# A change to a kernel

A Trainium2 kernel in raw Bass. Each change is traced through the code before it is run; then its result is given, and at the end why.

## The inputs

From the reference program:

~~~python
D_MODEL = 1024
BATCH = 1
SEQ = 256
DEPTH = 2
CTX_LEN = 256
GRID_W = 64
POOL_GROUPS = 4
POOL_WINDOWS = (2, 4, 8, 16)
POOL_GROUP_DIM = 64
POOL_WIDTH = POOL_GROUPS * POOL_GROUP_DIM
NA_HEADS = 4
NA_HEAD_DIM = 64
NA_WIDTH = NA_HEADS * NA_HEAD_DIM
NA_WIN_ROWS = 8
NA_WIN_COLS = 16
NA_QCOLS = 16
NA_KCOLS = NA_QCOLS + NA_WIN_COLS
SGU_GROUPS = 4
SGU_GROUP_DIM = 64
SGU_WIDTH = SGU_GROUPS * SGU_GROUP_DIM
SGU_CHUNK = 128
MLA_HEADS = 4
MLA_Q_RANK = 256
MLA_KV_RANK = 128
MLA_NOPE_DIM = 64
MLA_ROPE_DIM = 32
MLA_V_DIM = 64
MLA_WIDTH = MLA_HEADS * MLA_V_DIM
MLA_SCALE = (MLA_NOPE_DIM + MLA_ROPE_DIM) ** -0.5
ROPE_BASE = 10000.0
ATTN_Q_BLOCK = 128
MIX_WIDTH = POOL_WIDTH + NA_WIDTH + SGU_WIDTH + MLA_WIDTH
IN_A = POOL_WIDTH
IN_B = 3 * NA_WIDTH
IN_C = 2 * SGU_WIDTH
IN_D = MLA_Q_RANK + MLA_KV_RANK + MLA_ROPE_DIM
OFF_B = IN_A
OFF_C = OFF_B + IN_B
OFF_D = OFF_C + IN_C
IN_WIDTH = OFF_D + IN_D
N_EXPERTS = 16
N_EXPERT_GROUPS = 4
TOP_K = 2
D_EXPERT = 256
~~~

The reference program's inputs, by name, type and shape:

~~~text
x: float32 [1, 256, 1024]
c: float32 [1, 1024]
ctx: float32 [1, 256, 1024]
c_ctx: float32 [1024]
ada_w: float32 [2, 1024, 6144]
ada_b: float32 [2, 6144]
norm1_g: float32 [2, 1024]
norm2_g: float32 [2, 1024]
w_in: float32 [2, 1024, 1952]
w_out: float32 [2, 1024, 1024]
pool_w: float32 [2, 4, 64, 64]
pool_s: float32 [2, 256]
na_rpb: float32 [2, 4, 15, 31]
sgu_norm_g: float32 [2, 256]
sgu_w: float32 [2, 4, 128, 128]
sgu_b: float32 [2, 4, 128]
mla_q_norm_g: float32 [2, 256]
mla_w_uq: float32 [2, 256, 384]
mla_kv_norm_g: float32 [2, 128]
mla_w_ukv: float32 [2, 128, 512]
router_w: float32 [1024, 16]
router_b: float32 [16]
moe_w_gate: float32 [2, 16, 1024, 256]
moe_w_up: float32 [2, 16, 1024, 256]
moe_w_down: float32 [2, 16, 256, 1024]
final_g: float32 [1024]
~~~

## The kernel

This version passes the check below. Parts that the changes do not touch are left out, as marked.

~~~python
from contextlib import ExitStack
import numpy as np
import concourse.bass as bass
from concourse import mybir
F32 = mybir.dt.float32
F32R = mybir.dt.float32r
ALU = mybir.AluOpType
ACT = mybir.ActivationFunctionType
AX = mybir.AxisListType
P = 128
D = 1024
KC = D // P
S = 256
T = 2 * S
DEPTH = 2
GRID = 64
ROWS = S // GRID
IN_W = 1952
HEADS = 4
E = 16
FE = 256
SLOTS = P
# ... lines 23 to 29 left out
PAD = 8
PW = S + 2 * PAD
BW = 256
N_ADA, N_WIN, N_WOUT = 24, 8, 4
N_MOE = 3 * E
PER_LAYER = N_ADA + N_WIN + N_WOUT + N_MOE
SPLIT_PER_LAYER = PER_LAYER - N_ADA
ROUNDS = [T // SLOTS if l < DEPTH - 1 else S // SLOTS for l in range(DEPTH)]
RAW = 6
EARLY = 2
HL = 3
# ... lines 41 to 76 left out
        half, ch = g % 2, g // 2
# ... lines 78 to 82 left out
    for part in range(2 * P // ROPE):
        for half in range(2):
# ... lines 85 to 90 left out
def build(nc, a, out):
    with ExitStack() as ctx:
        def sem(name):
            return ctx.enter_context(nc.semaphore(name))
# ... lines 95 to 113 left out
        raw = [sb(f"raw{i}", [P, KC, BW]) for i in range(RAW)]
        ring_at = at[0]
        w_hi = [sb(f"w_hi{i}", [P, KC, BW], F32R) for i in range(HL)]
        w_lo = [sb(f"w_lo{i}", [P, KC, BW], F32R) for i in range(HL)]
# ... lines 118 to 137 left out
        G = Region(small_at, at[0] - small_at)
        xg_hi = G.sb("xg_hi", [P, KC, 2 * SLOTS], F32R)
        xg_lo = G.sb("xg_lo", [P, KC, 2 * SLOTS], F32R)
# ... lines 141 to 178 left out
        I = Region(area_at + 4096, area_size - 4096)
        x_tok = [I.sb(f"x_tok{t}", [P, D]) for t in range(4)]
        M = Region(area_at, area_size)
        y_sb = [M.sb(f"y_sb{i}", [P, D]) for i in range(2)]
        onehot = M.sb("onehot", [P, 4, 2 * SLOTS], F32R)
        hid_g = M.sb("hid_g", [P, FE])
        hid_m = M.sb("hid_m", [P, FE])
# ... lines 186 to 213 left out
        pair_hi = [xg_hi, nc.alloc_sbuf_tensor_at("pair_hi", [P, KC, 2 * SLOTS], F32R, offset=h_at + 2 * KC * T)]
        pair_lo = [xg_lo, nc.alloc_sbuf_tensor_at("pair_lo", [P, KC, 2 * SLOTS], F32R, offset=h_at + 6 * KC * T)]
        ada_first = [nc.alloc_sbuf_tensor_at(f"ada_first{i}", [P, KC, BW], F32, offset=h_at + 4 * KC * BW * i) for i in range(2)]
        h_tok = [nc.alloc_sbuf_tensor_at(f"h_tok{i}", [P, 4, D], F32R, offset=h_at + 4 * KC * T * i) for i in range(2)]
# ... lines 218 to 230 left out
        sq_tok = nc.alloc_sbuf_tensor_at("sq_tok", [P, 4, 512], F32, offset=area_at + 8192)
        y_tok = nc.alloc_sbuf_tensor_at("y_tok", [P, 2, D], F32, offset=ring_at)
        ident = const[:, C_ID:C_ID + P]
        ones = const[:, C_ONE:C_ONE + P]
# ... lines 235 to 240 stand in the diff
        s_bcast = sem("s_bcast")
        s_small, s_zero = sem("s_small"), sem("s_zero")
        s_vt, s_vec, s_cact, s_czero = sem("s_vt"), sem("s_vec"), sem("s_cact"), sem("s_czero")
        s_xt, s_xev = sem("s_xt"), sem("s_xev")
        s_rw, w_half, n_acc = sem("s_rw"), sem("w_half"), sem("n_acc")
        part_hi = sem("part_hi")
        split_hi, split_lo, used = sem("split_hi"), sem("split_lo"), sem("used")
        ada_mm, m_row, m_turn, s_mod = sem("ada_mm"), sem("m_row"), sem("m_turn"), sem("s_mod")
        NORMS = 2 * DEPTH + 1
        n_sqa, n_sqd, n_sum, n_root, n_rstd, n_bc, n_x, n_hi, n_lo = (sem(n) for n in (
            "n_sqa", "n_sqd", "n_sum", "n_root", "n_rstd", "n_bc", "n_x", "n_hi", "n_lo"))
        n_sqc, n_suc, n_squ, n_suu = sem("n_sqc"), sem("n_suc"), sem("n_squ"), sem("n_suu")
        n_fold, n_tile = sem("n_fold"), sem("n_tile")
        q_first = sem("q_first")
        n_h = [sem(f"n_h{i}") for i in range(2 * DEPTH)]
        d_half = sem("d_half")
        chain_d, chain_p = sem("chain_d"), sem("chain_p")
        s_swap, s_pads, s_wg, s_bias, s_pool = (sem(n) for n in ("s_swap", "s_pads", "s_wg", "s_bias", "s_pool"))
        proj_ea, proj_ed = sem("proj_ea"), sem("proj_ed")
        s_wt, s_wte = sem("s_wt"), sem("s_wte")
        s_lsum, s_lroot, s_lrstd, s_lbc, s_low = (sem(n) for n in ("s_lsum", "s_lroot", "s_lrstd", "s_lbc", "s_low"))
        s_up, s_qe, s_ke, s_ve, s_rot = (sem(n) for n in ("s_up", "s_qe", "s_ke", "s_ve", "s_rot"))
        s_gv, s_groot, s_gn, s_mix, s_go = (sem(n) for n in ("s_gv", "s_groot", "s_gn", "s_mix", "s_go"))
        t_sc, t_mx, t_ex, t_rc, t_na, t_nb, t_tr, t_pa, t_pd, t_pv, t_o = (sem(n) for n in (
            "t_sc", "t_mx", "t_ex", "t_rc", "t_na", "t_nb", "t_tr", "t_pa", "t_pd", "t_pv", "t_o"))
        m_ps, m_hi, m_lo, o_ev = sem("m_ps"), sem("m_hi"), sem("m_lo"), sem("o_ev")
        r_cs, r_ce, r_lt, r_le, r_lg, r_sc, r_sg, s_placed, s_se = (sem(n) for n in (
            "r_cs", "r_ce", "r_lt", "r_le", "r_lg", "r_sc", "r_sg", "s_placed", "s_se"))
        s_const2, s_sel, s_pos, s_more, q_tok, q_ta, q_td = (sem(n) for n in (
            "s_const2", "s_sel", "s_pos", "s_more", "q_tok", "q_ta", "q_td"))
        q_p, g_hi, g_lo, x_hi, x_lo, q_s, q_m, q_t, q_th, q_tl, q_ya, q_yd = (sem(n) for n in (
            "q_p", "g_hi", "g_lo", "x_hi", "x_lo", "q_s", "q_m", "q_t", "q_th", "q_tl", "q_ya", "q_yd"))
        q_out = [sem("q_out_even"), sem("q_out_odd")]
        q_row, q_c, q_ct, x_moe = sem("q_row"), sem("q_c"), sem("q_ct"), sem("x_moe")
        q_back = [sem(f"q_back{t}") for t in range(4)]
        s_ga = sem("s_ga")
        d_gp, d_gs, d_tp, d_ta, d_tb, d_yh, d_yl, d_c, d_f, d_x = (
            sem(n) for n in ("d_gp", "d_gs", "d_tp", "d_ta", "d_tb", "d_yh", "d_yl", "d_c", "d_f", "d_x"))
        f_y, f_bias, f_eva, f_evd, f_out = (sem(n) for n in ("f_y", "f_bias", "f_eva", "f_evd", "f_out"))
# ... lines 280 to 282 left out
        def blocks_before(l):
            return N_MOE * sum(n - 1 for n in ROUNDS[:l])
        def rounds_before(l):
            return sum(ROUNDS[:l])
        DENSE = E * rounds_before(DEPTH - 1)
        QUADS = N_ADA // 4
        def raw_of(l, r):
            n = raw_index(l, r)
            return ada_first[n - RAW] if RAW <= n < RAW + EARLY else raw[n % RAW]
        def landed(n):
            if RAW <= n < RAW + EARLY:
                return first_in[n - RAW], 16
            return loaded[n % RAW], 16 * (n // RAW + (n < RAW or n % RAW >= EARLY))
# ... lines 296 to 299 left out
        W_COLS = [6, 7, 5, 4, 0, 1, 2, 3]
# ... lines 301 to 304 left out
        IN_GAP, GAP_BANK = [9, 10], [0, 6]
# ... lines 306 to 361 left out
        MIX_BANK = {0: 0, 1: 1, 4: 7, 5: 2}
        MIX_PLACE = {0: 1, 1: 2, 4: 3, 5: 4}
        def mixed_by(l, c):
            kind, pair = ("na", c - 2) if c < 4 else ("mla", c - 6)
            return l * JOBS + max(i for i, job in enumerate(attention_jobs(l)) if job[0:2] == (kind, pair)) + 1
# ... lines 367 to 371 left out
        def nth(role, i, j):
            if isinstance(i, int):
                e = 2 * i + j
                if role < 2:
                    return 3 * e + role if e else 1 + role
                return min(3 * e + 5, N_MOE)
            return i * 6 + (3 * j + (role if role < 2 else 5))
        def raw_place(role, i, j):
            if isinstance(i, int):
                q = nth(role, i, j) - 1
                return q % RAW, q // RAW + 1
            q = 3 * j + (role if role < 2 else 5) - 1
            return q % RAW, i + (q // RAW + 1)
        def before(role, i, j):
            if isinstance(i, int) and 2 * i + j == 0:
                return 0
            return nth(role, i, j - 1)
        def round_start(l, k):
            m = rounds_before(l) + k
            r = N_ADA + N_WIN + N_WOUT
            s0 = split_index(l, r) + k * N_MOE
# ... lines 393 to 398 stand in the diff
            first = []
            def read_first():
                eng.wait_ge(s_more, l + 1)
                first.append(eng.value_load(more[0:1, 0:1], min_val=0, max_val=1))
            def one_more(k):
                finish(k - 1)
                one_round(k)
                if k + 1 < ROUNDS[l]:
                    last_or_more(k + 1, eng.value_load(more[0:1, k:k + 1], min_val=0, max_val=1))
                else:
                    finish(k)
                    rest(ROUNDS[l])
# ... lines 411 to 416 left out
            def from_round(k, again):
                with eng.If(again > 0):
# ... lines 419 to 421 left out
                    if k + 1 < ROUNDS[l]:
                        from_round(k + 1, eng.value_load(more[0:1, k:k + 1], min_val=0, max_val=1))
                with eng.Else():
                    skip(k, ROUNDS[l] - k)
# ... lines 426 to 430 left out
            if finish:
                finish(ROUNDS[l] - 1)
# ... lines 433 to 448 left out
        w_gate, w_up, w_down = a["moe_w_gate"], a["moe_w_up"], a["moe_w_down"]
        block = ctx.enter_context(nc.Block())
        @block.sync
        def _(sp):
            def free_slot(l, p):
                if p >= (RAW if l else 8):
                    bl, br = ORDER[l][p - RAW]
                    if br < N_ADA:
                        sp.wait_ge(ada_mm, bl * QUADS + br // 4 + 1)
                    else:
                        sp.wait_ge(split_hi, split_index(bl, br) + 1)
                        sp.wait_ge(split_lo, split_index(bl, br) + 1)
            def load_block(l, p):
                bl, r = ORDER[l][p]
                n = raw_index(bl, r)
                if r < N_ADA:
                    rows, cols = r % 4 * 2 * P, r // 4 * D
                    sp.dma_start(wide(raw_of(bl, r)),
                                 ada_w[bl][rows:rows + 2 * P, cols:cols + D].rearrange("(k p) n -> p k n", p=P)).then_inc(landed(n)[0], 16)
                    return
                if r < N_ADA + N_WIN:
                    src, c0 = w_in[bl], W_COLS[r - N_ADA] * BW
                    w = min(BW, IN_W - c0)
                else:
                    src, c0, w = w_out[bl], (r - N_ADA - N_WIN) * BW, BW
                sp.dma_start(raw_of(bl, r)[:, :, 0:w],
                             src[:, c0:c0 + w].rearrange("(k p) n -> p k n", p=P)).then_inc(loaded[n % RAW], 16)
            def small_loads(l):
                if l:
                    sp.wait_ge(used, split_index(l, N_ADA))
                else:
                    sp.dma_start(const[:, N_FIRST:N_CONST], a["const"][:, N_FIRST:N_CONST]).then_inc(s_const, 16)
                    sp.dma_start(rw_in[:, :, :], a["router_w"].rearrange("(k p) e -> p k e", p=P)).then_inc(s_bcast, 16)
                    sp.dma_start(rb_row[:, :], bass.AP(a["router_b"].tensor, 0, [[0, P], [1, E]])).then_inc(s_bcast, 16)
                sp.wait_ge(s_zero, l + 1)
                sp.wait_ge(m_turn, 9 if l else 2)
                pw = a["pool_w"]
                for half in range(2):
                    src = bass.AP(pw.tensor, (l * 4 + half) * 4096, [[64, 64], [8192, 2], [1, 64]])
                    sp.dma_start(pool_bd[64 * half:64 * half + 64, :, 64 * half:64 * half + 64], src).then_inc(s_small, 16)
                for c in range(2):
                    heads = a["mla_w_uq"][l][c * P:(c + 1) * P, :].rearrange("p (h m) -> p h m", m=QK)
                    for m0, m1 in ((0, NOPE), (NOPE, QK)):
                        sp.dma_start(w_uq[:, c, HEADS * m0:HEADS * m1].rearrange("p (h m) -> p h m", h=HEADS),
                                     heads[:, :, m0:m1]).then_inc(s_small, 16)
                sp.dma_start(w_ukv[:, :], a["mla_w_ukv"][l]).then_inc(s_small, 16)
                sp.dma_start(sgu_g[:, :], bass.AP(a["sgu_norm_g"].tensor, l * S, [[0, P], [1, S]])).then_inc(s_small, 16)
                sp.dma_start(sgu_w[:, :, :], a["sgu_w"][l].rearrange("g p q -> p g q")).then_inc(s_small, 16)
                rp = a["na_rpb"]
                for half in range(2):
                    src = bass.AP(rp.tensor, (2 * l + half) * HEADS * 6 * P, [[1, GRID], [P, HEADS * 6], [1, GRID]])
                    sp.dma_start(na_bias[64 * half:64 * half + 64, :, :, :].rearrange("p h r c -> p (h r) c"), src).then_inc(s_small, 16)
            for t in range(4):
                sp.dma_start(x_tok[t][:, :], a["x" if t < 2 else "ctx"][(t % 2) * P:(t % 2 + 1) * P, :]).then_inc(s_xin, 16)
            for p in range(RAW):
                load_block(0, p)
            for l in range(DEPTH):
                for p in range(RAW, len(ORDER[l])):
# ... lines 507 to 509 left out
                    if l and ORDER[l][p] == (l, 4 * (IN_GAP[1] % QUADS)):
                        sp.wait_ge(q_back[1], 32)
                    load_block(l, p)
                def one_round(k, l=l):
                    m, s0, n0 = round_start(l, k)
                    def load(role, i, j):
                        q, _ = raw_place(role, i, j)
                        if k == 0 and isinstance(i, int) and nth(role, i, j) <= RAW:
                            free_slot(l, len(ORDER[l]) + nth(role, i, j) - 1)
# ... lines 519 to 532 stand in the diff
                            load(1, i, j)
                        if e != 0:
                            load(2, i, j - 1)
                    steps(sp, step, 1, k)
                def from_round(k):
                    one_round(k)
                    if k + 1 < ROUNDS[l]:
                        if k == 0:
                            sp.wait_ge(s_more, l + 1)
                        again = sp.value_load(more[0:1, k:k + 1], min_val=0, max_val=1)
                        with sp.If(again > 0):
                            from_round(k + 1)
                        with sp.Else():
# ... lines 546 to 548 left out
                def next_layer(k):
                    m, s0, n0 = round_start(l, k)
                    if l + 1 == DEPTH:
                        sp.wait_ge(used, s0 - 1)
                        sp.dma_start(gain_row[:, :], bass.AP(a["vec1"].tensor, 2 * DEPTH * D, [[0, P], [1, D]])).then_inc(s_vecin, 16)
                        return
                    for q in range(RAW):
# ... lines 556 to 561 stand in the diff
                from_round(0)
            sp.wait_ge(f_eva, 1)
            sp.dma_start(out[0:P, 0:512], y_tok[:, 0, 0:512]).then_inc(f_out, 16)
            sp.wait_ge(f_evd, 1)
            sp.dma_start(out[0:P, 512:D], y_tok[:, 0, 512:D]).then_inc(f_out, 16)
            sp.wait_ge(f_out, 64)
        @block.gpsimd
        def _(pool):
# ... lines 570 to 574 left out
            def swap(l):
                n = raw_index(l, N_ADA + 1)
                pool.wait_ge(*landed(n))
                rk = raw[n % RAW]
                for half in range(2):
                    for part in range(2):
                        to, fr = 160 + 16 * part + 8 * half, 128 + 16 * part + 8 * (1 - half)
                        last = pool.tensor_copy(rk[:, :, to:to + 8], rk[:, :, fr:fr + 8])
                last.then_inc(s_swap, 1)
            def small_weights(l):
# ... lines 585 to 597 left out
                for c in range(2):
                    for half in range(2):
                        for part in range(2):
                            to, fr = 16 * part + 8 * half, 16 * part + 8 * (1 - half)
                            last = pool.tensor_copy(w_uqs[:, c, :, to:to + 8], w4[:, c, :, fr:fr + 8])
                last.then_inc(s_wg, 1)
                for h in range(HEADS):
                    last = pool.tensor_tensor(na_bias[:, h, :, :], na_bias[:, h, :, :],
# ... lines 606 to 609 left out
            for l in range(DEPTH):
# ... lines 611 to 626 left out
                for g, w in enumerate((win_a, win_b, win_a, win_b)):
                    ch, p0 = g // 2, 64 * (g % 2)
                    sl = w[p0:p0 + 64, ch, 0:ns, PAD:PAD + S]
# ... lines 630 to 672 left out
                def take_from(n):
                    for par in range(2):
                        pool.wait_ge(q_out[par], 16 * (E // 2) * (rounds_before(l) + n))
                    for t in range(2 * ns):
                        for i in range(2):
                            pool.indirect_dma_start(y_back[:, t, i, :], None, y_rows[0:n * E * SLOTS, :],
                                                    bass.IndirectOffsetOnAxis(ap=pick_row[:, t, i:i + 1], axis=0)).then_inc(q_back[t], 16)
# ... lines 680 to 682 left out
        def _(act):
# ... lines 684 to 686 left out
            def split(l, r):
                n, slot = raw_index(l, r), slot_of(r)
                act.wait_ge(*landed(n))
# ... lines 690 to 702 left out
                act.activation(w_hi[slot][:, :, 0:w], raw[n % RAW][:, :, 0:w], ACT.Copy).then_inc(split_hi, 1)
            def split_part(l, p):
# ... lines 705 to 710 left out
                if k == 0:
                    act.wait_ge(*landed(n))
# ... lines 713 to 715 left out
            def norm(i, width, which, l):
# ... lines 717 to 772 left out
                if which == 1:
                    act.wait_ge(r_sc, l + 1)
                    act.activation(score[:, 0:width // P, :], score[:, 0:width // P, :], ACT.Sigmoid).then_inc(r_sg, 1)
                    def high(k):
                        act.wait_ge(q_tok, l * KC + k + 1)
                        act.activation(h_tok[0][:, 0:width // P, k * P:(k + 1) * P],
                                       bank[TOK_BANK[k]][:, 0:width].rearrange("p (t d) -> p t d", d=P), ACT.Copy).then_inc(q_ta, 1)
# ... lines 780 to 821 left out
            for l in range(DEPTH):
# ... lines 823 to 925 left out
                for c in MIX_ORDER:
                    if c in MIX_BANK:
                        act.wait_ge(m_ps, 4 * l + MIX_PLACE[c])
                        src = bank[MIX_BANK[c]][:, 0:width]
                    else:
                        act.wait_ge(t_o, mixed_by(l, c))
                        src = o_feat[:, c, 0:width]
                    scale = vec[:, V_PS + 2 * l + c:V_PS + 2 * l + c + 1] if c < 2 else 1.0
                    act.activation(h_hi[:, c, 0:width], src, ACT.Identity if c < 2 else ACT.Copy, scale=scale).then_inc(m_hi, 1)
                act.dma_start(const2[:, :], a["const2"]).then_inc(s_const2, 16)
                def split_expert(l, k, role, i, j, last=False):
# ... lines 937 to 942 stand in the diff
                        act.wait_ge(used, done(l, N_ADA + N_WIN))
                    else:
                        act.wait_ge(used, before(role, i, j) + s0)
                    slot = 0 if last else role
                    act.activation(w_hi[slot][:, :, :], raw[q][:, :, :], ACT.Copy).then_inc(split_hi, 1)
# ... lines 948 to 952 left out
                def one_round(k, at_end=None, l=l):
# ... lines 954 to 959 left out
                    def y_store(i, j, y_rows_=y_rows.rearrange("(k e p) d -> k e p d", e=E, p=SLOTS)):
                        act.wait_ge(q_ya, 2 * i + (m * E + j + 1))
                        act.wait_ge(q_yd, 2 * i + (m * E + j + 1))
                        act.dma_start(y_rows_[k, bass.ds(2 * i + j, 1), :, :].rearrange("a p d -> p (a d)"),
                                      y_sb[j % 2][:, :]).then_inc(q_out[j % 2], 16)
                    def step(i, j, e):
                        if (e is None or e < E) and j % 2 == 0:
                            for half in range(2):
                                act.wait_ge(g_hi, 2 * i + (m * E + half + 1))
                                for b in range(2):
                                    ins = act.activation(xg_hi[:, 4 * half + 2 * b:4 * half + 2 * b + 2, :].rearrange("p k n -> p (k n)"),
                                                         bank[2 * half + b][:, :], ACT.Copy)
                                ins.then_inc(x_hi, 1)
# ... lines 973 to 989 left out
                        if e is None or e < E:
                            act.wait_ge(used, nth(1, i, j) + s0)
                            act.wait_ge(q_m, 2 * i + (m * E + j))
                            act.activation(hid_g[:, :], bank[4][:, 0:FE], ACT.Silu).then_inc(q_s, 1)
# ... lines 994 to 999 left out
                def skip(k, n, l=l):
# ... lines 1001 to 1003 left out
                    act.sem_inc(split_hi, N_MOE * n)
                    for sem_ in (x_hi, q_th, q_ya, q_s):
                        act.sem_inc(sem_, E * n)
                    for sem_ in q_out:
                        act.wait_ge(sem_, 16 * (E // 2) * m)
                        act.sem_inc(sem_, 16 * (E // 2) * n)
                def dense_round(k, at_end=None, l=l):
                    m, s0, n0 = round_start(l, k)
                    for e in range(E + 1):
                        if e == E - 1 and at_end:
                            at_end()
                        if e < 2:
                            for half in range(2):
                                act.wait_ge(g_hi, DENSE + 4 * k + 2 * e + half + 1)
# ... lines 1018 to 1020 left out
                                ins.then_inc(x_hi, 1)
# ... lines 1022 to 1028 left out
                        if e >= 1:
                            if e != E:
                                split_expert(l, k, 2, (e - 1) // 2, (e - 1) % 2)
                            act.wait_ge(q_t, DENSE + k * E + e)
# ... lines 1033 to 1039 left out
                        if e < E:
                            act.wait_ge(used, order(1, e) + s0)
                            act.wait_ge(q_m, DENSE + k * E + e)
                            act.activation(hid_g[:, :], bank[4][:, 0:FE], ACT.Silu).then_inc(q_s, 1)
# ... lines 1044 to 1065 left out
        def _(pe):
            def product(dst, w_hi_, w_lo_, x_hi_, x_lo_, first, last):
                pe.matmul(dst, w_hi_, x_hi_, start=first, stop=False)
                pe.matmul(dst, w_hi_, x_lo_, start=False, stop=False)
                return pe.matmul(dst, w_lo_, x_hi_, start=False, stop=last)
# ... lines 1071 to 1082 left out
            def modulate(q, dst):
                for k in range(KC):
                    l, j = quad(q)[k // 2]
                    if k % 2 == 0:
                        pe.wait_ge(*landed(raw_index(l, j)))
# ... lines 1088 to 1091 left out
            def turn(q, dst):
                pe.wait_ge(m_row, q + 1)
                rows = gap_row if q in IN_GAP else mod_row
# ... lines 1095 to 1150 left out
                                    start=(half == 0), stop=(half == 1))
                ins.then_inc(n_suu, 1)
            def tile_sum(t):
                pe.wait_ge(n_fold, t + 2)
                pe.matmul(bank[3][:, t:t + 1], fold_t[:, t, :], ones[:, 0:1], start=True, stop=True).then_inc(n_tile, 1)
# ... lines 1156 to 1161 stand in the diff
                    pe.wait_ge(d_x, KC * (k - 1) + c + 1)
                    for t in range(2):
                        ins = pe.transpose(tile_half(t, c // 4)[:, (c % 4) * P:(c % 4 + 1) * P], x_t[:, c, t * P:(t + 1) * P], ident)
                    ins.then_inc(f_y, 1)
            for l in range(DEPTH):
# ... lines 1167 to 1188 left out
                def by_feature(n, dst, c0, m, width, l=l):
                    s = W_SLOT[n]
                    for k in range(KC):
                        ins = product(dst[0:m, 0:width], w_hi[s][:, k, c0:c0 + m], w_lo[s][:, k, c0:c0 + m],
                                      h_hi[:, k, 0:width], h_lo[:, k, 0:width], k == 0, k == KC - 1)
                    return ins
                def by_token(n, dst, t, l=l):
                    s = W_SLOT[n]
                    for k in range(KC):
                        pe.matmul(dst, h_hi[:, k, t * P:(t + 1) * P], w_hi[s][:, k, :], start=(k == 0), stop=False)
                        pe.matmul(dst, h_hi[:, k, t * P:(t + 1) * P], w_lo[s][:, k, :], start=False, stop=False)
                        ins = pe.matmul(dst, h_lo[:, k, t * P:(t + 1) * P], w_hi[s][:, k, :], start=False, stop=(k == KC - 1))
                    return ins
                def up_q(part, dst, l=l):
                    for c in range(2):
                        ins = pe.matmul(dst[:, 0:width], w_uq[:, c, part * P:(part + 1) * P], q_low[:, c, 0:width], start=(c == 0), stop=(c == 1))
# ... lines 1205 to 1402 left out
                for b in range(N_WOUT):
# ... lines 1404 to 1406 left out
                    for c in range(2):
                        for n, k in enumerate(MIX_ORDER):
                            if b == 0 and c == 0:
                                pe.wait_ge(m_lo, l * KC + max(n + 1, 2))
                            ins = product(bank[2 * b + c][:, 0:width], w_hi[s][:, k, c * P:(c + 1) * P], w_lo[s][:, k, c * P:(c + 1) * P],
# ... lines 1412 to 1455 left out
                for k in range(KC):
# ... lines 1457 to 1459 left out
                    if k == 7:
                        pe.wait_ge(q_td, l * KC + 1)
                    for t in range(nt):
                        ins = pe.transpose(bank[TOK_BANK[k]][:, t * P:(t + 1) * P], nh[:, k % 2, t * P:(t + 1) * P], ident)
                    ins.then_inc(q_tok, 1)
                    if k == KC - 3:
                        positions()
                def wait_copies(part, half, l=l):
                    if part == 0:
                        pe.wait_ge(q_ta, l * KC + 4 * (half + 1))
                    else:
                        pe.wait_ge(q_td, l * KC + (8 if half else 6))
                def one_round(k, at_end=None, l=l, nt=nt):
                    m, s0, n0 = round_start(l, k)
                    def gather(i, part, first):
                        if part == 0:
                            pe.wait_ge(q_p, i + (m * (E // 2) + 1))
                        for half in range(2):
                            if first:
                                wait_copies(part, half)
                            if part == 1:
                                pe.wait_ge(x_hi, 2 * i + (m * E + half + 1))
# ... lines 1482 to 1488 stand in the diff
                        pe.wait_ge(split_lo, nth(2, i, j) + s0)
                        pe.wait_ge(q_tl, 2 * i + (m * E + j + 1))
                        if m or e != 0:
                            pe.wait_ge(q_ya, 2 * i + (m * E + j))
                            pe.wait_ge(q_yd, 2 * i + (m * E + j))
                        slot = 0 if e == E - 1 else 2
                        wh = w_hi[slot][:, :, :].rearrange("p (f k) n -> p f (k n)", f=2)
                        wl = w_lo[slot][:, :, :].rearrange("p (f k) n -> p f (k n)", f=2)
                        for n in range(2):
                            for f in range(2):
                                cs = slice(n * 512, (n + 1) * 512)
                                ins = product(bank[6 + n][:, :], ht_hi[j % 2][:, f, :], ht_lo[j % 2][:, f, :],
                                              wh[:, f, cs], wl[:, f, cs], f == 0, f == 1)
                        ins.then_inc(used, 1)
                    def step(i, j, e):
                        even = j % 2 == 0 and (e is None or e < E)
                        if even:
# ... lines 1506 to 1508 left out
                        if even:
# ... lines 1510 to 1516 left out
                                ins = pe.transpose(bank[5][:, f * P:(f + 1) * P], hid_m[:, f * P:(f + 1) * P], ident)
                            ins.then_inc(q_t, 1)
                        if e is None or e < E:
                            for role in range(2):
# ... lines 1521 to 1533 stand in the diff
                    m, s0, n0 = round_start(l, k)
                    pe.wait_ge(used, s0)
                    pe.sem_inc(used, N_MOE * n)
                    for sem_ in (g_hi, g_lo, q_t):
                        pe.sem_inc(sem_, E * n)
                def dense_round(k, at_end=None, l=l, nt=nt):
                    m, s0, n0 = round_start(l, k)
                    def gather(i, part):
                        for half in range(2):
                            if k == 0 and i == 0:
                                wait_copies(part, half)
                            if part == 1:
                                pe.wait_ge(x_hi, DENSE + 4 * k + 2 * i + half + 1)
                            elif i == 1:
                                pe.wait_ge(x_lo, DENSE + 4 * k + half + 1)
# ... lines 1549 to 1555 stand in the diff
                    pe.wait_ge(q_p, DENSE // 2 + k + 1)
                    if k:
                        pe.wait_ge(d_x, KC * k)
                    for e in range(E + 1):
                        if e == E - 1 and at_end:
# ... lines 1561 to 1582 left out
                        if e >= 1:
                            pe.wait_ge(q_m, DENSE + k * E + e)
                            if e == 1:
                                pe.wait_ge(d_gs, k + 1)
                            else:
                                pe.wait_ge(q_th, DENSE + k * E + e - 1)
                                pe.wait_ge(q_tl, DENSE + k * E + e - 1)
                            for f in range(2):
                                ins = pe.transpose(bank[5][:, f * P:(f + 1) * P], hid_m[:, f * P:(f + 1) * P], ident)
                            ins.then_inc(q_t, 1)
                        if e < E:
                            for role in range(2):
# ... lines 1595 to 1607 stand in the diff
                    pe.wait_ge(split_lo, order(2, e) + s0)
                    pe.wait_ge(q_tl, DENSE + k * E + e + 1)
                    if e == 0:
                        pe.wait_ge(d_ta, k + 1)
                        pe.wait_ge(d_tb, k + 1)
# ... lines 1613 to 1615 left out
                    wh = w_hi[slot][:, :, :].rearrange("p (f k) n -> p f (k n)", f=2)
                    wl = w_lo[slot][:, :, :].rearrange("p (f k) n -> p f (k n)", f=2)
                    for n in range(2):
                        for f in range(2):
                            cs = slice(n * 512, (n + 1) * 512)
                            ins = product(bank[6 + n][:, :], ht_hi[e % 2][:, f, :], ht_lo[e % 2][:, f, :], wh[:, f, cs], wl[:, f, cs],
# ... lines 1622 to 1625 left out
                def dense_combine(g, k):
                    for c in range(KC):
                        dst = bank[c // 2][:, (c % 2) * S:(c % 2 + 1) * S]
                        pe.wait_ge(d_yh, 8 * k + 2 * g + c // 4 + 1)
                        if c == 0 and g == 0:
                            pe.wait_ge(x_lo, DENSE + 4 * k + 4)
# ... lines 1632 to 1647 left out
        @block.vector
        def _(dve):
# ... lines 1650 to 1654 left out
            def split(l, r):
# ... lines 1656 to 1659 left out
                dve.tensor_tensor(w_lo[slot][:, :, 0:w], raw[n % RAW][:, :, 0:w], w_hi[slot][:, :, 0:w].bitcast(F32),
# ... lines 1661 to 1672 left out
            def take_rows(q, src):
# ... lines 1674 to 1676 left out
                rows = gap_row if q in IN_GAP else mod_row
                dve.tensor_copy(rows[:, q % 2, :], src[:, 0:BW]).then_inc(m_row, 1)
# ... lines 1679 to 1759 left out
            for l in range(DEPTH):
# ... lines 1761 to 1876 left out
                def low_mix(c):
# ... lines 1878 to 1884 left out
                    else:
                        src = bank[MIX_BANK[c]][:, 0:width] if c in MIX_BANK else o_feat[:, c, 0:width]
# ... lines 1887 to 1922 left out
                def add_gated(dc, src, gate, signal):
                    for s in range(ns):
                        sl = slice(s * S, (s + 1) * S)
# ... lines 1926 to 1928 left out
                def split_expert(l, k, role, i, j, last=False):
                    m, s0, n0 = round_start(l, k)
                    q, _ = raw_place(role, i, j)
                    dve.wait_ge(split_hi, nth(role, i, j) + s0)
                    slot = 0 if last else role
                    dve.tensor_tensor(w_lo[slot][:, :, :], raw[q][:, :, :], w_hi[slot][:, :, :].bitcast(F32), ALU.subtract).then_inc(split_lo, 1)
# ... lines 1935 to 1965 left out
                def low(k):
                    dve.wait_ge(q_ta, l * KC + k + 1)
                    dve.tensor_tensor(h_tok[1][:, 0:nt, k * P:(k + 1) * P],
                                      bank[TOK_BANK[k]][:, 0:width].rearrange("p (t d) -> p t d", d=P),
                                      h_tok[0][:, 0:nt, k * P:(k + 1) * P].bitcast(F32), ALU.subtract).then_inc(q_td, 1)
                se, sl, ro, ga = sel[:, 0:nt, :], slot[:, 0:nt, :], row[:, 0:nt, :], gates[:, 0:nt, :]
# ... lines 1972 to 2038 left out
                def further_rounds_and_rows(l=l, nt=nt, ne=ne, se=se, cm=cm, ro=ro, ga=ga):
# ... lines 2040 to 2043 left out
                    dve.tensor_copy(more[:, 0:ROUNDS[l] - 1], col[:, 61:60 + ROUNDS[l]]).then_inc(s_more, 1)
# ... lines 2045 to 2061 left out
                def one_round(k, at_end=None, l=l):
                    m, s0, n0 = round_start(l, k)
                    def step(i, j, e):
# ... lines 2065 to 2073 left out
                        if (e is None or e < E) and j % 2 == 0:
                            for half in range(2):
# ... lines 2076 to 2079 left out
                                ins.then_inc(x_lo, 1)
# ... lines 2081 to 2091 left out
                        if e is None or e < E:
                            dve.wait_ge(q_s, 2 * i + (m * E + j + 1))
                            dve.wait_ge(q_t, 2 * i + (m * E + j))
                            dve.tensor_tensor(hid_m[:, :], bank[4][:, FE:2 * FE], hid_g[:, :], ALU.mult).then_inc(q_m, 1)
# ... lines 2096 to 2103 left out
                def skip(k, n, l=l):
# ... lines 2105 to 2107 left out
                    dve.sem_inc(split_lo, N_MOE * n)
                    dve.sem_inc(q_p, E // 2 * n)
                    for sem_ in (x_lo, q_m, q_tl, q_yd):
                        dve.sem_inc(sem_, E * n)
                def dense_round(k, at_end=None, l=l):
# ... lines 2113 to 2118 left out
                    for e in range(E + 1):
# ... lines 2120 to 2126 left out
                        if e < 2:
                            for half in range(2):
                                dve.wait_ge(g_lo, DENSE + 4 * k + 2 * e + half + 1)
# ... lines 2130 to 2132 left out
                                ins.then_inc(x_lo, 1)
# ... lines 2134 to 2138 left out
                        if e >= 1:
                            p = (e - 1) % 2
                            dve.wait_ge(q_th, DENSE + k * E + e)
# ... lines 2142 to 2149 left out
                        if e < E:
                            dve.wait_ge(q_s, DENSE + k * E + e + 1)
                            dve.wait_ge(q_t, DENSE + k * E + e)
# ... lines 2153 to 2189 left out
    for half in range(2):
# ... lines 2191 to 2202 left out
~~~

## The check

Each version is built for the chip and then run in the instruction-level simulator with its race detector on. The run must end, and the outputs must be finite and agree with the reference within bounds. A version can fail by a data race, a semaphore race, a deadlock, NaN or inf, wrong values, a read of memory that it has not written, or a refusal by the build. The simulator fills memory that was never written with NaN and refuses most reads of bytes that still belong to an earlier tile.

## Change 1, to the kernel above

~~~diff
--- before.py
+++ after.py
@@ -235,6 +235,7 @@
         eps = const[:, C_EPS:C_EPS + 1]
         bank = [ctx.enter_context(nc.psum_tensor(f"bank{i}", [P, 512], F32)) for i in range(8)]
         loaded = [sem(f"loaded{i}") for i in range(RAW)]
+        loaded_b = [sem(f"loaded_b{i}") for i in range(RAW)]
         first_in = [sem(f"first_in{i}") for i in range(EARLY)]
         s_ident = sem("s_ident")
         s_const, s_vecin, s_xin, s_xevd = sem("s_const"), sem("s_vecin"), sem("s_xin"), sem("s_xevd")
@@ -393,6 +394,10 @@
             n0 = raw_index(l, r) + k * N_MOE
             assert n0 % RAW == 0
             return m, s0, n0 // RAW
+        def features(rows, c):
+            return rows.rearrange("p (f k) -> p k f", k=KC)[:, c, :]
+        def gate_up(block, c):
+            return block[:, :, :].rearrange("p (r c) n -> p r c n", r=2)[:, :, c, :]
         def order(role, e):
             return nth(role, e // 2, e % 2)
         def rounds(eng, l, one_round, skip, finish=None, rest=None):
@@ -519,14 +524,15 @@
                         else:
                             sp.wait_ge(split_hi, nth(role, i, j) + (s0 - RAW))
                             sp.wait_ge(split_lo, nth(role, i, j) + (s0 - RAW))
-                        src = (w_gate, w_up, w_down)[role][l][bass.ds(2 * i + j, 1)]
-                        dst = raw[q][:, :, :]
-                        if role < 2:
-                            src = src.rearrange("a (k p) n -> p (a k) n", p=P)
-                        else:
-                            src = src.rearrange("a (f p) n -> p (a f) n", p=P)
-                            dst = dst.rearrange("p (f k) n -> p f (k n)", f=2)
-                        sp.dma_start(dst, src).then_inc(loaded[q], 16)
+                        for part, landed in enumerate((loaded[q], loaded_b[q])):
+                            dst = raw[q][:, 4 * part:4 * part + 4, :]
+                            if role < 2:
+                                src = (w_gate, w_up)[part][l][bass.ds(2 * i + j, 1)]
+                                src = src.rearrange("a (p k) n -> p (a k) n", k=KC)[:, 4 * role:4 * role + 4, :]
+                            else:
+                                src = w_down[l][bass.ds(2 * i + j, 1)].rearrange("a (f p) n -> p (a f) n", p=P)[:, part, :]
+                                dst = dst.rearrange("p k n -> p (k n)")
+                            sp.dma_start(dst, src).then_inc(landed, 16)
                     def step(i, j, e):
                         if e != E:
                             load(0, i, j)
@@ -556,6 +562,8 @@
                         if k < ROUNDS[l]:
                             sp.wait_ge(loaded[q], 16 * (n0 - (q < EARLY)))
                             sp.sem_inc(loaded[q], 16 * (N_MOE // RAW) * (ROUNDS[l] - k))
+                            sp.wait_ge(loaded_b[q], 16 * (N_MOE // RAW) * m)
+                            sp.sem_inc(loaded_b[q], 16 * (N_MOE // RAW) * (ROUNDS[l] - k))
                         sp.wait_ge(split_hi, s0 - RAW + q + 1)
                         sp.wait_ge(split_lo, s0 - RAW + q + 1)
                         load_block(l + 1, q)
@@ -937,6 +945,7 @@
                     m, s0, n0 = round_start(l, k)
                     q, n = raw_place(role, i, j)
                     act.wait_ge(loaded[q], n * 16 + 16 * (n0 - (q < EARLY)))
+                    act.wait_ge(loaded_b[q], n * 16 + 16 * (N_MOE // RAW) * m)
                     if last:
                         act.wait_ge(used, nth(0, i, j) + s0)
                     elif k == 0 and isinstance(i, int) and nth(role, i, j) == 1:
@@ -1156,6 +1165,7 @@
             def tile_row(t):
                 pe.wait_ge(n_rstd, roots_before(2) + t + 1)
                 pe.transpose(bank[7][:, t * P:(t + 1) * P], rstd[:, t:t + 1].to_broadcast([P, P]), ident).then_inc(n_bc, 1)
+            gate_and_up = bank[4][:, :].rearrange("p (r n) -> p r n", r=2)
             pe.wait_ge(s_ident, 16)
             def rest(k):
                 for c in range(KC):
@@ -1482,7 +1492,7 @@
                             for c in range(4 * half, 4 * half + 4):
                                 for t in range(nt):
                                     ins = pe.matmul(bank[c // 2][:, (c % 2) * 2 * SLOTS:(c % 2 + 1) * 2 * SLOTS],
-                                                    h_tok[part][:, t, c * P:(c + 1) * P], onehot[:, t, :],
+                                                    features(h_tok[part][:, t, :], c), onehot[:, t, :],
                                                     start=(t == 0), stop=(t == nt - 1))
                             ins.then_inc((g_hi, g_lo)[part], 1)
                     def down(i, j, e):
@@ -1521,13 +1531,13 @@
                                 pe.wait_ge(split_lo, nth(role, i, j) + s0)
                                 if role == 0 and (m or e != 0):
                                     pe.wait_ge(q_m, 2 * i + (m * E + j))
-                                for c in range(KC):
-                                    if even and role == 0 and c % 4 == 0:
-                                        pe.wait_ge(x_hi, 2 * i + (m * E + 2))
-                                        pe.wait_ge(x_lo, 2 * i + (m * E + c // 4 + 1))
+                                if even:
+                                    pe.wait_ge(x_hi, 2 * i + (m * E + 2))
+                                    pe.wait_ge(x_lo, 2 * i + (m * E + role + 1))
+                                for c in range(4 * role, 4 * role + 4):
                                     sl = slice((j % 2) * SLOTS, (j % 2 + 1) * SLOTS)
-                                    ins = product(bank[4][:, role * FE:(role + 1) * FE], xg_hi[:, c, sl], xg_lo[:, c, sl],
-                                                  w_hi[role][:, c, :], w_lo[role][:, c, :], c == 0, c == KC - 1)
+                                    ins = product(gate_and_up, xg_hi[:, c, sl], xg_lo[:, c, sl],
+                                                  gate_up(w_hi[role], c % 4), gate_up(w_lo[role], c % 4), c == 0, c == KC - 1)
                                 ins.then_inc(used, 1)
                     steps(pe, step, 2, k, at_end)
                 def skip(k, n, l=l):
@@ -1549,7 +1559,7 @@
                             for c in range(4 * half, 4 * half + 4):
                                 for t in range(nt):
                                     ins = pe.matmul(bank[c // 2][:, (c % 2) * 2 * SLOTS:(c % 2 + 1) * 2 * SLOTS],
-                                                    h_tok[part][:, t, c * P:(c + 1) * P],
+                                                    features(h_tok[part][:, t, :], c),
                                                     onehot_g[:, t, 2 * i * SLOTS:(2 * i + 2) * SLOTS],
                                                     start=(t == 0), stop=(t == nt - 1))
                             ins.then_inc((g_hi, g_lo)[part], 1)
@@ -1595,13 +1605,13 @@
                                 pe.wait_ge(split_lo, order(role, e) + s0)
                                 if role == 0:
                                     pe.wait_ge(q_m, DENSE + k * E + e)
-                                for c in range(KC):
-                                    if e % 8 == 0 and role == 0 and c % 4 == 0:
-                                        pe.wait_ge(x_hi, DENSE + 4 * k + e // 4 + 2)
-                                        pe.wait_ge(x_lo, DENSE + 4 * k + e // 4 + c // 4 + 1)
+                                if e % 8 == 0:
+                                    pe.wait_ge(x_hi, DENSE + 4 * k + e // 4 + 2)
+                                    pe.wait_ge(x_lo, DENSE + 4 * k + e // 4 + role + 1)
+                                for c in range(4 * role, 4 * role + 4):
                                     i, sl = e // 8, slice((e // 4 % 2) * SLOTS, (e // 4 % 2 + 1) * SLOTS)
-                                    ins = product(bank[4][:, role * FE:(role + 1) * FE], pair_hi[i][:, c, sl], pair_lo[i][:, c, sl],
-                                                  w_hi[role][:, c, :], w_lo[role][:, c, :], c == 0, c == KC - 1)
+                                    ins = product(gate_and_up, pair_hi[i][:, c, sl], pair_lo[i][:, c, sl],
+                                                  gate_up(w_hi[role], c % 4), gate_up(w_lo[role], c % 4), c == 0, c == KC - 1)
                                 ins.then_inc(used, 1)
                 def dense_down(e, k, l=l):
                     m, s0, n0 = round_start(l, k)
~~~

### Trace

1. Hunks in order.
- `loaded_b`: six new semaphores.
- `features(rows, c)` gives a `[P, 128]` view with step 8 of a 1024-wide row. `gate_up(block, c)` gives a `[P, 2, 256]` view of a `[P, 8, 256]` block.
- SP expert `load`: two DMAs per block, halves `[:, 0:4, :]` and `[:, 4:8, :]` of `raw[q]`, on `loaded[q]` and `loaded_b[q]`.
- `next_layer`: a wait on `loaded_b[q]` and a `sem_inc` for skipped rounds.
- ACT `split_expert`: a second wait.
- PE: `gate_and_up` is `bank[4]` as `[P, 2, 256]`.
- Both gathers: the stationary operand becomes `features(h_tok[part][:, t, :], c)`.
- Both gate/up loops: role 0 runs c 0..3, role 1 runs c 4..7, over 512 columns; the `x_hi`/`x_lo` waits move.

2. Do the load shapes agree? For role 0, part 0, the source is `w_gate[l][e]` as `"a (p k) n -> p (a k) n"`, k=8, cut to 0:4: `[128, 4, 256]`, and the destination is `[128, 4, 256]`. Part 1 takes `w_up` into blocks 4..7. Role 1 takes k 4..7 of both. For role 2, `[:, part, :]` is `[128, 1024]`, and the destination `"p k n -> p (k n)"` is 4*256 = 1024. The old f=0 half filled the first 1024 elements, and so does part 0, so `wh` in `down` still reads the right rows. The name `landed` is local to `load`; `free_slot` and `load_block` have their own scope. The printed lines of `load` do not call the outer function.

3. Does `loaded_b` count correctly? Each expert block adds 16 to its slot, and 48 blocks over 6 slots give 8 per round. ACT waits for `n*16 + 16*8*m`. The first trip, m=0, n=1, waits 16; the last block of round 0 has n=8 and waits 128; in round 1 the first waits 144. With k rounds run in layer 0, SP waits `128*m`, m=k, then adds `128*(4-k)`, reaching 512. Layer 1 has m=4 and waits 512+16. The counts agree. Could the next DMA on the same slot fill a pending wait? It is issued only after `split_hi` and `split_lo` of the earlier block, and those follow ACT's wait. One semaphore per in-flight half also meets the Trainium skill's DMA page on completion counts. Each semaphore is waited to its full 16. DVE's `split_lo` follows `split_hi`, so it is covered for both halves.

4. Is the new product algebra right? Gathered chunk c holds features f*8+c on partition f. Weight row p*8+k is on partition p in chunk k. Role 0, c=0: `xg_hi[:, 0, sl]` against gate and up k=0. Role 1, c=4: `c % 4` is 0, block 0 of the second load is k=4. They agree. The output is 128 x 512 fp32, exactly one bank. `start` is true only at c=0, `stop` only at c=7; between the roles PE only waits. Under the PSUM page's zero-region rule, c=0 clears the whole bank and nothing clears it again before c=7.

5. May PE overwrite the up half of `bank[4]` earlier than before? Role 0 waits `q_m` for `2i + m*E + j`, which is incremented by the DVE multiply that reads `bank[4][:, FE:2*FE]` and `hid_g`. For e=1 it waits 1. That multiply follows `q_s`, so ACT's read of the gate half is done too. The consumers wait `used` for `nth(1, i, j)`, after c=7. No overlap arises.

6. Are the slots and copies safe? `used` is still incremented once per role, after the last read of that role's slot. For the pair, role 0 waits `x_hi` 2 and `x_lo` 1, reading chunks 0..3; role 1 waits `x_lo` 2, reading chunks 4..7. In the dense loop e=0 gives `x_hi` 2 and `x_lo` 1 and 2; e=8 gives `x_hi` 4 and `x_lo` 3 and 4. Each agrees with copies made per half of the chunks.

7. Are the operands legal? `gate_up` has a 256-element inner run and a step of 1024 elements inside one partition; partitions come from dim 0. `features` steps 8 fp32 elements, 32 bytes, in the stationary operand, aligned to the element. That costs time only. The printed semaphore names sum to roughly 155 with the new six.

8. Who writes the bytes that `features` reads, and what does PE wait for? `high(k)` writes `h_tok[0][..., k*P:(k+1)*P]` and increments `q_ta`; `low(k)` does the same in `h_tok[1]` for `q_td`. Before the change, half 0 used c 0..3, columns 0..511, that is k 0..3. Now c=0 reads columns 0, 8, ..., 1016, so it touches every one of the eight column blocks. The wait did not move: `wait_copies(0, 0)` asks for `q_ta >= l*KC + 4`, and `wait_copies(1, 0)` for `q_td >= l*KC + 6`. By themselves they cover blocks 0..3 and 0..5. Half 0 therefore reads blocks 4..7 of the high part, and 6 and 7 of the low part, without a direct wait.

9. Does something else order them? PE's own transposes for k=7 precede the gather, but the copies are on ACT and DVE and finish later. The k=7 transpose waits `q_td >= l*KC + 1`. The `q_p` wait comes from DVE's one-hot. If every `low(k)` stands before that increment in DVE's stream, `low(7)` has waited `q_ta >= l*KC + 8`, and both parts would be covered. The calls of `low` and the increment of `q_p` are left out. `positions()` is issued after k=5, so routing work can be ready while k=6 and 7 are still being copied. The threshold of 6 for half 0 leaves two low copies still to be covered by the half-1 wait. Those separate thresholds would do nothing were `q_p` behind all eight copies.

10. Does `x_hi` help part 1? ACT's gather copy for half 0 comes after its `high` copies on a strict FIFO, so it orders the high part. It says nothing about DVE's `low(6)` and `low(7)`, and it comes too late for part 0, half 0. The dense gather at `k == 0 and i == 0` uses the same `wait_copies` and has the same gap in part 0, half 0.

11. Weighing. Loads, counts, accumulation and bank 4 close. What stays open is the reordered feature view in the first gather of each layer, whose waits still describe contiguous quarters and halves. Only an unseen DVE order could close it. The forecast is a data race on `h_tok` between the first gather's matmuls and the copies of the later column blocks, met in layer 0, with stale values as the weaker alternative.

Verdict before the run: it fails with a data race (chance of passing: 36 in 100).

### Result

The version failed with a data race.

~~~text
RaceCondition: Single-core race (core 0)
READ(h_tok0_153) without proper synchronization with prior op WRITE(h_tok0_153) which is Activation instruction #195, but this READ is only synchronized with Activation instructions through #194.
Prior Instruction I-2095 : ACT Activation wait:S[q_tok]>=7 out=[dt.float32r@h_tok0_153_set+768:[[4096, 128], [1024, 4], [1, 128]]] in=[dt.float32@bank7_set:[[512, 128], [1, 512]], 0, 1, 0] func=ActivationFunctionType.Copy  update:S[q_ta]++1
Current Instruction I-5931 :  PE Matmult wait:S[q_ta]>=4 out=[dt.float32@bank0_set:[[512, 128], [1, 256]]] in=[dt.float32r@onehot_119_set:[[1024, 128], [1, 256]], dt.float32r@h_tok0_153_set:[[4096, 128], [8, 128]]] start_tensor_calc=True stop_tensor_calc=False tile_size=(128, 128) tile_position=(0, 0) 
~~~

## Trying a fix

Step 8 found this fault. PE's `I-5931` reads `h_tok0_153` with step 8 after `q_ta>=4`, and nothing orders that read after ACT's `I-2095`, the k=6 copy at `+768`. Both waits in `wait_copies` must ask for all `KC` copies; that also mends `q_td` and the dense gather.

~~~diff
--- before.py
+++ after.py
@@ -1477,7 +1477,7 @@
                 def wait_copies(part, half, l=l):
                     if part == 0:
-                        pe.wait_ge(q_ta, l * KC + 4 * (half + 1))
+                        pe.wait_ge(q_ta, l * KC + KC)
                     else:
-                        pe.wait_ge(q_td, l * KC + (8 if half else 6))
+                        pe.wait_ge(q_td, l * KC + KC)
                 def one_round(k, at_end=None, l=l, nt=nt):
                     m, s0, n0 = round_start(l, k)
~~~

With both thresholds at eight copies, every column block is complete before any strided read of either part. The counts are ones that half 1 already awaited, and no increment changes. A deadlock would need a late copy placed behind a half-0 gather result on ACT or DVE, which is unlikely. A hidden race on `bank[4]`, whose up half is now written by role 0, remains the larger risk. Chance of passing: 84 in 100.

The patched version passed the check.

The run confirms the patched pair of waits; the version was not run on a chip. It cures the fault: all eight copies of a part now precede its first strided read. What it gives up is an early start of half 0, which the new view does not allow. The `q_td` line was not tested alone, and the dense gather needs no edit of its own, because it calls the same helper.

## Why change 1 failed

The deciding rule is in the code and the message: a reader needs the count of the last copy that it touches, or another ordering that puts that copy before the read. Before the change, gather chunk c read only the column block written by copy c, so half 0 (c 0 to 3) was protected by a count of four on `q_ta`, and six on `q_td` was enough. The Trainium skill's architecture overview calls unsynchronised engines sharing memory a real hazard, so a chip could gather stale columns; not run.

The trace in hindsight. The forecast of the trace was right, and step 8 decided it. The message shows that other ordering reached #194, so block 6 is the first one exposed. Step 9 rested on left-out lines and kept `q_p` open; the message settles that neither it nor anything else orders the copy of block 6 in the high part. No run tested the waits of the low part or of the dense gather alone; the patched version covers both. The closed counts of steps 3 and 6 agree with the pass.

To carry over. When a change turns a contiguous slice into a strided view of a buffer filled block by block, recompute which blocks each read touches and compare that with every partial-count wait and any other ordering in front of it, including waits in helpers that the diff leaves alone.
